# A change to a kernel

A Trainium2 kernel in raw Bass. Each change is traced through the code before it is run; then its result is given, and at the end why.

## The inputs

From the reference program:

~~~python
D_MODEL = 1024
BATCH = 1
SEQ = 512
DEPTH = 2
N_MIXERS = 2
HEAD_DIM = 64
A_Q_HEADS = 12
A_KV_HEADS = 4
A_GROUP = A_Q_HEADS // A_KV_HEADS
WINDOW = 128
BLOCK = 128
SPAN = BLOCK + 2 * WINDOW
B_HEADS = 12
GRID_W = 64
NB_ROWS_MAX = 8
NB_COLS = 16
MEM_HEADS = 4
MEM_LEN = 256
N_BUCKETS = 32
MAX_DISTANCE = 128
D_FF = -(-8 * D_MODEL // (3 * 256)) * 256
RMS_EPS = 1e-6
A_IN = (A_Q_HEADS + 2 * A_KV_HEADS + MEM_HEADS) * HEAD_DIM
B_IN = (3 * B_HEADS + MEM_HEADS) * HEAD_DIM
MIX_WIDTH = (A_Q_HEADS + MEM_HEADS) * HEAD_DIM
NEG = -1e30
DEPTH_2 = 1
CHUNK = 64
RWKV_HEAD_DIM = 64
RWKV_WIDTH = D_MODEL
RWKV_HEADS = RWKV_WIDTH // RWKV_HEAD_DIM
CONV_WIDTH = D_MODEL
CONV_KERNEL = 31
DECAY_LORA = D_MODEL // 16
A_LORA = D_MODEL // 16
V_LORA = D_MODEL // 32
G_LORA = D_MODEL // 8
D_FF_2 = -(-8 * D_MODEL // (3 * 256)) * 256
N_IN_COLS = 3 * RWKV_WIDTH + 2 * CONV_WIDTH + 2 * D_MODEL
LN_EPS = 1e-5
GN_EPS = 64e-5
_drawn_inputs = setup_inputs
def setup_inputs(seed=0):
    out = dict(first_inputs(seed))
    for name, value in second_inputs(seed + 1).items():
        if name != "x":
            out[name + "_2"] = value
    return out
def setup_inputs(seed=0):
    import zlib
    import numpy as np
    out = dict(_drawn_inputs(seed))
    spreads = {}
    factors = {'sink_a': 8.0,
     'post_ffn_norm_2': 3.04,
     'decay_w1_2': 3.373,
     'decay_w2_2': 3.676,
     'gn_w_2': 4.063,
     'gn_b_2': 48.262,
     'conv_b_2': 8.0,
     'conv_ln_b_2': 36.916,
     'conv_ln_w_2': 5.798}
    for name, (base, spread) in spreads.items():
        noise = np.random.default_rng([zlib.crc32(name.encode()), seed]).standard_normal(out[name].shape)
        drawn = base * np.exp(spread * noise) if base else spread * noise
        out[name] = __import__('jax').numpy.asarray(drawn.astype(out[name].dtype))
    for name, factor in factors.items():
        out[name] = (out[name] * factor).astype(out[name].dtype)
    return out
~~~

## The kernel

This version passes the check below. Parts that the changes do not touch are left out, as marked.

~~~python
import numpy as np
import concourse.bass as bass
from concourse import mybir
from contextlib import ExitStack
P = 128
D = 1024
KD = D // P
TOK = 512
NT = TOK // P
HD = 64
HEADS = 12
MEM = 256
# ... lines 13 to 21 left out
SPAN_A = 384
SPAN_B = 256
GRID_R, GRID_C = 8, 64
# ... lines 25 to 35 left out
def constants():
# ... lines 37 to 60 left out
    c["out_of_window"] = np.tile(np.where(np.abs(rel) > 128, np.float32(NEG), np.float32(0)), (HEADS, 1))
# ... lines 62 to 85 left out
CONST_SHAPES = {k: v.shape for k, v in constants().items()}
# ... lines 87 to 94 left out
def build(nc, t, out, scratch):
# ... lines 96 to 99 left out
    with ctx:
# ... lines 101 to 104 left out
        sg = Signals()
        base = 16512
        cursor = [base]
        def at(name, shape, offset, dt=f32):
            return nc.alloc_sbuf_tensor_at(name, shape, dt, offset=offset)
        def take(name, shape, dt=f32):
            n = 4 * int(np.prod(shape[1:]))
            o = cursor[0]
            cursor[0] = o + (n + 31) // 32 * 32
            return at(name, shape, o, dt)
# ... lines 115 to 121 left out
        sinks = take("sinks", [P, HEADS])
# ... lines 123 to 157 left out
        vtok = at("vtok", [P, 5, HEADS * HD], big + 28672)
        bias_a = at("bias_a", [P, HEADS, SPAN_A], big + 44032)
        bias_b = at("bias_b", [P, HEADS, 3, SPAN_B], big + 44032)
        so = big + 44032 + 36864
        score = at("score", [P, 4, 388], so)
        pT = at("pT", [P, 3, SPAN_A], so + 6208)
        tok_out = at("tok_out", [P, 2, 8, HD], so + 6208 + 4608)
        rpb_raw = at("rpb_raw", [P, HEADS, 8, 32], so)
# ... lines 166 to 170 left out
        table_s = at("table_s", [32, HEADS], so + 2048)
        oow_s = at("oow_s", [HEADS, 512], so + 2112)
        tvec_s = at("tvec_s", [HEADS, 512], so + 4160)
# ... lines 174 to 184 left out
        for n, shape in (("lab_eye", [P, RH, 2 * C]), ("triT", [P, RH, 2 * C]), ("lak", [P, 2, RH, C]),
                         ("mrbk", [P, 2, RH, C])):
            wk[n] = at("wk_" + n, shape, o)
# ... lines 188 to 236 left out
        l = linear("q0", 2)
# ... lines 238 to 270 left out
        L = {}
        panels = []
        g = 0
        for l in linears:
            l.p0, l.g0 = len(panels), g
# ... lines 276 to 287 left out
        hh, hl = sg["h_hi_ready"], sg["h_lo_ready"]
        def units(layer):
            lst = []
            for tile in range(8):
                for e in range(2):
                    for blk in range(NT):
# ... lines 294 to 302 left out
                        elif layer == 0:
# ... lines 304 to 311 left out
                            u["bias"] = bias_a[:, head, c0:c0 + u["w"]]
# ... lines 313 to 334 left out
        U = {0: units(0), 1: units(1)}
        NU = 64
        memory_windows = [(i * P, P) for i in range(MEM // P)]
        V_WINDOWS = {"mv0": memory_windows, "mv1": memory_windows, "v0": [(i * P, P) for i in range(NT)],
                     "v1": [(0, 64), (64, 128), (192, 128), (320, 128), (448, 64)]}
        V_FIRST = {"mv0": 0, "mv1": 2, "v0": 4, "v1": 6, "end": 12}
        block = ctx.enter_context(nc.Block())
        loaded_at, count = [], [0] * 4
        for p, pan in enumerate(panels):
            count[p % 4] += 32 if pan.split else 16
            loaded_at.append(count[p % 4])
        lora = L["lora"]
        def freed(eng, g):
            eng.wait_ge(bank_free[g % 4], g // 4 + 1)
        products = []
        for j in range(NC // 2):
            products += [(k, j) for k in ("labT", "lakT", "mrbT", "mrkT", "v", "b_tok", "k_tok", "tri_first")]
            for l in range(1, 6):
                products += [("z", (j, l)), ("tri", (j, l)), ("triT", (j, l))]
                if l == 1:
                    products += [("lv", j)]
            for i in (2 * j, 2 * j + 1):
                products += [("x", i), ("u", i), ("ys", i)]
        product_at = {p: m for m, p in enumerate(products)}
        def side(block):
            return slice(64 * block, 64 * block + 64)
        def parts(kind, half, i, bank):
            hs = slice(8 * half, 8 * half + 8)
            src = ps[:, bank, :].rearrange("p (h n) -> p h n", n=C)
            if kind == "u":
                return [(wk["uv"][side(i % 2), i % 2, hs, :], src[side(i % 2)])]
            if kind in ("tri", "lv"):
                return [(wk[{"lv": "xx"}.get(kind, kind)][:, hs, :], src)]
            if kind == "triT":
                by_chunk = ps[:, bank, :].rearrange("p (c b s) -> p c b s", b=2, s=C)
                return [(wk["triT"][side(cb), 8 * half + e:8 * half + 8:2, C * cb:C * cb + C], by_chunk[side(e), :, cb, :])
                        for cb in range(2) for e in range(2)]
            name, other = {"v": ("uv", 1), "b_tok": ("bk", 0), "k_tok": ("bk", 1)}[kind]
            return [(wk[name][side(cb ^ other), cb, hs, :], src[side(cb)]) for cb in range(2)]
        bank_out = [sg[f"bank_out{i}"] for i in range(8)]
        def half_out(eng, kind, i, half):
            m = product_at[(kind, i)]
            eng.wait_ge(bank_out[2 * (m % 4) + half], m // 4 + 1)
        def product_out(eng, kind, i):
            half_out(eng, kind, i, 0)
            half_out(eng, kind, i, 1)
        vec_loads = []
        i = 0
        while i < len(VECS):
            name = VECS[i]
            cnt = VECS.count(name)
            if name == "r_k_2":
                rows = t[name][0].rearrange("(c e) n -> c (e n)", e=2)
            else:
                a = t[name] if len(t[name].shape) == 2 else t[name][0]
                rows = a.rearrange("v (c p) -> (v c) p", p=P)
            r0, done = i * KD, 0
            while done < cnt * KD:
                m = min(cnt * KD - done, P - (r0 + done) % P)
                vec_loads.append((vec_rows[(r0 + done) % P:(r0 + done) % P + m, (r0 + done) // P, :],
                                  rows[done:done + m, :]))
                done += m
            i += cnt
        taps_rows = t["conv_dw_2"][0].rearrange("v (c p) -> (v c) p", p=P)
        vec_loads.append((vec_rows[:, 2, :], taps_rows[0:P, :]))
        vec_loads.append((vec_rows[0:TAPS * KD - P, 3, :], taps_rows[P:TAPS * KD, :]))
        tmp_flat = [at(f"tmpf{i}", [P, TOK], h_off + 2112 * i)[:, :] for i in range(10)]
        out_s = at("out_s", [P, NT, D], big)
        conv_steps = [(c, s) for c0 in range(0, KD, 2) for s in range(TAPS) for c in (c0, c0 + 1)]
        T_GATE = KD * 5
        def scale_by_decay(dve, c):
            dve.wait_ge(sg["decay"], 3 * (c + 1))
            d = tmp[2 * (c % 2)]
            inv = tmp_flat[2 * (c % 2) + 1]
            r, kk = (u[:, c, :].rearrange("p (n t) -> p n t", t=C) for u in (u_r, u_kk))
            nc.vector.tensor_tensor(r, r, d[:, :, 1:C + 1], ALU.mult)
            dve.wait_ge(sg["b_ready"], c + 1)
            nc.vector.scalar_tensor_tensor(kk, kk, -1.0, d[:, :, 0:C], ALU.mult, ALU.mult)
            nc.vector.tensor_tensor(u_k[:, c, :], u_k[:, c, :], inv, ALU.mult).then_inc(sg["k_tilde"], 1)
        @block.sync
# ... lines 415 to 437 stand in the diff
                    sp.dma_start(dst[:, :, 64:128], pan.src[1]).then_inc(loaded[p % 4], 16)
                else:
                    sp.dma_start(dst, pan.src).then_inc(loaded[p % 4], 16)
            for i in range(NT):
                sp.wait_ge(sg["out_ready"], 2 * i + 2)
                sp.dma_start(out[0, i * P:(i + 1) * P, :], out_s[:, i, :]).then_inc(sg["stored"], 16)
            sp.wait_ge(sg["stored"], 16 * NT)
        @block.gpsimd
        def _(pool):
            nxt = [0]
            def split_lo(upto):
                while nxt[0] < min(upto, len(panels)):
                    p = nxt[0]
                    pan = panels[p]
                    if pan.scale is not None:
                        pool.wait_ge(loaded[p % 4], loaded_at[p])
                        for k in range(KD):
                            for half in range(2):
                                mu = vec("mu_wag_2", k, half if pan.scale == "wa" else 2)
                                r = raw[:, p % 4, k, 64 * half:64 * half + 64]
                                last = nc.gpsimd.tensor_scalar(r, r, mu, None, ALU.mult)
                        last.then_inc(sg["raw_scaled"], 1)
                    pool.wait_ge(hi_done, p + 1)
                    if p >= 2:
                        pool.wait_ge(used, p - 1)
                    src, hi, lo = raw[:, p % 4, 0:pan.kc, :], w_hi[p % 2][:, 0:pan.kc, :], w_lo[p % 2][:, 0:pan.kc, :]
                    nc.gpsimd.tensor_tensor(lo, src, hi.bitcast(f32), ALU.subtract).then_inc(lo_done, 1)
# ... lines 465 to 481 stand in the diff
                ul = U[layer]
                def put_sink(i):
                    if i < NU and ul[i]["sink"] is not None:
                        if i >= 4:
                            pool.wait_ge(sg["t_done"], b0 + i - 3)
                        w = ul[i]["w"]
                        nc.gpsimd.tensor_copy(score[:, i % 4, w:w + 1], ul[i]["sink"]).then_inc(sg["sink_put"], 1)
                def widen(tile):
                    for e in range(2):
                        b, src = ul[8 * tile + 4 * e]["from"]
                        ins = nc.gpsimd.tensor_scalar(q_wide[:, e, tile, :], src, head_ones[:, 64 * b:64 * b + 1], None, ALU.mult)
                    ins.then_inc(sg["q_wide_ready"], 1)
                pool.wait_ge(used, last_reader[2 if layer == 0 else 5])
                for g in range(L[f"qm{layer}"].g0 + L[f"qm{layer}"].groups - 4, L[f"qm{layer}"].g0 + L[f"qm{layer}"].groups):
                    freed(pool, g)
                for i in range(NU):
                    if i % 8 == 0:
                        widen(i // 8)
                    put_sink(i)
            added = [0]
            def add_residual(name, src):
                split_lo(L[name].p1 + 2)
                for c in range(KD):
                    added[0] += 1
                    pool.wait_ge(sg["post_scaled"], added[0])
# ... lines 507 to 513 stand in the diff
            add_residual("down0", h_out)
            split_lo(L["qm1"].p1 + 2)
            attention(1)
            add_residual("out1", mix_out)
            split_lo(L["gu1"].p1)
            add_residual("down1", h_out)
            split_lo(lora.p0 + 2)
            pool.wait_ge(sg["x_new"], 8 * 5)
            pool.dma_start(scratch["x"], x_res[:, :, :]).then_inc(sg["x_out"], 16)
            for n in ("lora", "conv_in"):
                split_lo(L[n].p1)
            split_lo(L["z"].p0 + 1)
            for c in range(2 * KD):
                split_lo(L["z"].p0 + c + 2)
                freed(pool, L["z"].g0 + c)
                pool.dma_start(scratch["z"][c], z_t[c % 2]).then_inc(sg[f"z_out{c % 2}"], 16)
            split_lo(L["rkv"].p1)
            split_lo(L["conv_out"].p0 + 2)
            for par in range(2):
                pool.wait_ge(sg[f"z_out{par}"], 16 * KD)
            for c in range(KD):
                split_lo(L["conv_out"].p0 + c + 2)
                if c >= 2:
                    freed(pool, L["conv_out"].g0 + c - 2)
                pool.dma_start(gate_t[c % 2], scratch["z"][KD + c]).then_inc(sg[f"zc_in{c % 2}"], 16)
                if c >= 1:
                    freed(pool, L["conv_out"].g0 + c - 1)
                    pool.dma_start(scratch["conv"][c - 1], z_t[(c - 1) % 2]).then_inc(sg[f"conv_part_out{(c - 1) % 2}"], 16)
            freed(pool, L["conv_out"].g0 + KD - 1)
            pool.dma_start(scratch["conv"][KD - 1], z_t[(KD - 1) % 2]).then_inc(sg[f"conv_part_out{(KD - 1) % 2}"], 16)
            split_lo(L["rwkv_out"].p0 + 2)
            pool.wait_ge(used, L["conv_out"].p1)
            pool.dma_start(w2_wide[0:64, :], t["decay_w2_2"][0]).then_inc(sg["w2a2_loaded"], 16)
            pool.dma_start(a2_wide[64:128, :], t["a_2_2"][0]).then_inc(sg["w2a2_loaded"], 16)
            pool.dma_start(starts[:, :], t["chunk_starts"]).then_inc(sg["w2a2_loaded"], 16)
            for c in range(KD):
                pool.wait_ge(sg["rk_ready"], c + 1)
                nc.gpsimd.tensor_tensor(u_b[:, c, :], u_b[:, c, :], u_kk[:, c, :], ALU.mult).then_inc(sg["b_ready"], 1)
                pool.wait_ge(sg["bonus_v"], c + 1)
                pool.dma_start(scratch["bonus"][c], tmp_flat[4 + c % 2]).then_inc(sg[f"bonus_out{c % 2}"], 16)
            pool.wait_ge(sg["b_ready"], KD)
            for c in range(KD):
                pool.wait_ge(sg["decay"], 3 * (c + 1))
                nc.gpsimd.tensor_tensor(u_b[:, c, :], u_b[:, c, :], tmp_flat[2 * (c % 2) + 1], ALU.mult
                                        ).then_inc(sg["b_tilde"], 1)
            for par in range(2):
                pool.wait_ge(sg[f"bonus_out{par}"], 16 * KD // 2)
            pool.wait_ge(sg["w_sig"], KD)
            pool.wait_ge(sg["b_tilde"], KD)
            pool.wait_ge(sg["k_tilde"], KD)
            pool.dma_start(g2[:, :], t["g_2_2"][0]).then_inc(sg["g2_loaded"], 16)
            nc.gpsimd.memset(wk["lab_eye"][:, :, :], 0.0)
            nc.gpsimd.memset(wk["triT"][:, :, :], 0.0).then_inc(sg["cleared"], 1)
            for j in range(NC // 2):
                for half in range(2):
                    half_out(pool, "labT", j, half)
                    for cb in range(2):
                        w = wk["lab_eye"][side(cb), half::2, C * cb:C * cb + C]
                        ins = nc.gpsimd.tensor_tensor(w, w, masks[side(cb), M_EYE:M_EYE + 1, :].broadcast_to([64, 8, C]), ALU.add)
                    ins.then_inc(sg["lab_eye"], 1)
                pool.wait_ge(sg["lab_eye"], 2 * j + 2)
                for half in range(2):
                    for cb in range(2):
                        b = (side(cb), slice(8 * half, 8 * half + 8), slice(C * cb, C * cb + C))
                        ins = nc.gpsimd.tensor_tensor(wk["triT"][b], wk["lab_eye"][b],
                                                      masks[side(cb), M_UP:M_UP + 1, :].broadcast_to([64, 8, C]), ALU.mult)
                    ins.then_inc(sg["triT_first"], 1)
            product_out(pool, "ys", NC - 1)
            for c in range(KD):
                pool.dma_start(u_v[:, c, :], scratch["bonus"][c]).then_inc(sg["bonus_in"], 16)
            pool.wait_ge(sg["x_out"], 16)
            pool.dma_start(x_res[:, :, :], scratch["x"]).then_inc(sg["x_in_again"], 16)
            for par in range(2):
                pool.wait_ge(sg[f"conv_part_out{par}"], 16 * KD // 2)
            for c in range(KD):
                pool.dma_start(u_kk[:, c, :], scratch["z"][c]).then_inc(sg["merge_in"], 16)
                pool.dma_start(u_b[:, c, :], scratch["conv"][c]).then_inc(sg["merge_in"], 16)
            split_lo(L["rwkv_out"].p1)
            split_lo(L["out2"].p1)
            pool.wait_ge(sg["x_in_again"], 16)
# ... lines 594 to 597 left out
        def _(act):
# ... lines 599 to 605 left out
            def split_hi(upto):
                while nxt[0] < min(upto, len(panels)):
                    p = nxt[0]
                    pan = panels[p]
                    if pan.scale is not None:
                        act.wait_ge(sg["raw_scaled"], 1 + (p > lora.p0 + 2))
# ... lines 612 to 618 left out
            def groups(name):
                l = L[name]
                for i in range(l.groups):
                    last = l.p0 + (i + 1) * l.per_group
# ... lines 623 to 651 left out
            def prenorm_late(version, x_count, gain, name):
# ... lines 653 to 658 left out
                split_hi(L[name].p0 + 4)
                std()
            def evac_squares(name, dst, sq, permuted=False):
                for i, b in groups(name):
                    src, d, q = ps[:, b, :], dst[:, i, :], sq[:, i, :]
                    if permuted:
                        src = src.rearrange("p (c r) -> p r c", r=GRID_R)
# ... lines 666 to 752 left out
            act.dma_start(sinks[:, :], bass.AP(t["sink_a"].tensor, t["sink_a"].offset, [[0, P], [1, HEADS]])
# ... lines 754 to 759 left out
            values("mv0", MEM)
# ... lines 761 to 764 left out
            copy_out("mk1", lambda i: mkT[:, 1, i, :])
            values("mv1", MEM)
            prenorm(2, 0, lambda c: vec("norm_mix_pre", c, 0))
            copy_out("q0", lambda i: qT[:, i, :], HD ** -0.5)
# ... lines 769 to 774 left out
            prenorm_late(4, 8, lambda c: vec("norm_ffn_pre", c, 0), "gu0")
# ... lines 776 to 886 left out
        def _(dve):
# ... lines 888 to 919 left out
            def low(version, src, gain=None, width=TOK):
                for c in range(KD):
                    dve.wait_ge(hh, KD * version + c + 1)
                    a, hi, lo = src[:, c, 0:width], h_hi[:, c, 0:width].bitcast(f32), h_lo[:, c, 0:width]
                    if gain:
                        nc.vector.scalar_tensor_tensor(lo, a, gain(c), hi, ALU.mult, ALU.subtract).then_inc(hl, 1)
                    else:
                        nc.vector.tensor_tensor(lo, a, hi, ALU.subtract).then_inc(hl, 1)
            def low_of_chunk(version, src, gain, c):
                dve.wait_ge(hh, KD * version + c + 1)
                nc.vector.scalar_tensor_tensor(h_lo[:, c, :], src[:, c, :], gain(c), h_hi[:, c, :].bitcast(f32),
                                               ALU.mult, ALU.subtract).then_inc(hl, 1)
# ... lines 932 to 947 left out
            def prenorm(post, version, gain, permuted=False):
# ... lines 949 to 951 left out
                for c in range(KD + 1):
                    if c < KD:
                        a, b, o = x_res[:, c, :], ps[:, 5, :], h_sq[:, c, :]
                        if permuted:
                            a, b = (v.rearrange("p (r c) -> p c r", c=GRID_C) for v in (a, b))
                            o = o.rearrange("p (c r) -> p c r", r=GRID_R)
# ... lines 958 to 960 left out
            def ffn(post, version, gain, tag):
# ... lines 962 to 973 left out
                for f in range(KF):
                    g = l.g0 + 2 * f
                    dve.wait_ge(used, l.p0 + 2 * f + 1)
# ... lines 977 to 981 left out
                    dve.wait_ge(used, l.p0 + 2 * f + 2)
                    nc.vector.tensor_tensor(hid[:, f % 2, :], ps[:, (g + 1) % 4, :], spread_s[:, :], ALU.mult
                                            ).then_inc(bank_free[(g + 1) % 4], 1)
                    freed(dve, g + 1)
                    dve.wait_ge(sg["silu_ready"], n["gate"])
                    nc.vector.tensor_tensor(hid[:, f % 2, :], hid[:, f % 2, :], silu[:, f % 2, :], ALU.mult
                                            ).then_inc(sg["hid_ready"], 1)
                low_of(KF - 1)
                n["hid"] += KF
            def attention(layer):
                b0 = NU * layer
                v0 = 3 if layer == 0 else 6
                ul = U[layer]
                def normalise(tile):
                    k = tile % 2
                    dve.wait_ge(sg["pv_done"], b0 + 8 * tile + 8)
                    link(nc.vector.reciprocal(row_sum[:, k, :], row_sum[:, k, :]))
                    nc.vector.tensor_tensor(tok_out[:, k, :, :], ps[:, 6 + k, :].rearrange("p (u d) -> p u d", d=HD),
                                            row_sum[:, k, :].unsqueeze(2).broadcast_to([P, 8, HD]), ALU.mult
                                            ).then_inc(sg["o_norm"], 1)
                def output(tile):
                    dve.wait_ge(hh, KD * v0 + tile + 1)
                    nc.vector.tensor_tensor(h_lo[:, tile, :], ps[:, 6 + tile % 2, :],
                                            h_hi[:, tile, :].bitcast(f32), ALU.subtract).then_inc(hl, 1)
                sinks_put = 0
                for i, u in enumerate(ul):
                    b = i % 4
                    dve.wait_ge(sg["s_done"], b0 + i + 1)
                    if i >= 4:
                        dve.wait_ge(sg["t_done"], b0 + i - 3)
                    if u["bias"] is None:
                        nc.vector.tensor_reduce(row_max[:, b:b + 1], ps[:, i % 3, 0:u["w"]], AX.X, ALU.max,
                                                negate=True).then_inc(sg["max_done"], 1)
                    else:
                        link(nc.vector.tensor_tensor(score[:, b, 0:u["w"]], ps[:, i % 3, 0:u["w"]], u["bias"], ALU.add))
                        w = u["w"]
                        if u["sink"] is not None:
                            sinks_put += 1
                            dve.wait_ge(sg["sink_put"], sinks_put)
                            w += 1
                        nc.vector.tensor_reduce(row_max[:, b:b + 1], score[:, b, 0:w], AX.X, ALU.max,
                                                negate=True).then_inc(sg["max_done"], 1)
                    if i % 8 == 5 and i > 8:
                        normalise(i // 8 - 1)
                    if i % 8 == 1 and i > 16:
                        output(i // 8 - 2)
                output(6)
                normalise(7)
                output(7)
            nc.vector.memset(vec_rows[:, :, :], 0.0).then_inc(sg["rows_clear"], 1)
            dve.wait_ge(sg["load_t"], 1)
            nc.vector.tensor_copy(vecs[:, :], ps[:, 4, :]).then_inc(sg["vecs_ready"], 1)
            for c in range(KD):
                dve.wait_ge(sg["load_t"], c + 2)
                nc.vector.tensor_copy(memT[:, c, :], ps[:, 4 + (c + 1) % 4, 0:MEM]).then_inc(sg["mem_t_copied"], 1)
            for c in range(KD):
                dve.wait_ge(sg["load_t"], c + 10)
                nc.vector.tensor_copy(x_res[:, c, :], ps[:, 4 + (c + 9) % 4, :]).then_inc(sg["x_new"], 1)
            dve.wait_ge(sg["vecs_ready"], 1)
            for i in range(3):
                v = (V0["mu_rkv_2"] + i) * KD
                nc.vector.tensor_scalar(omu[:, i, :], vecs[:, v:v + KD], -1.0, 1.0, ALU.mult, ALU.add)
            v = V0["k_a_2"] * KD
            nc.vector.tensor_scalar(omu[:, 3, :], vecs[:, v:v + KD], -1.0, 1.0, ALU.mult, ALU.add
                                    ).then_inc(sg["omu_ready"], 1)
            dve.wait_ge(sg["tvec_done"], 1)
            nc.vector.tensor_tensor(tvec_s[:, :], ps[0:HEADS, 7, :], oow_s[:, :], ALU.add).then_inc(sg["tvec_ready"], 1)
            steps = from_squares()
            for c in range(KD):
                steps(c)
                if c:
                    dve.wait_ge(sg["sum_step"], n["step"])
                    nc.vector.tensor_tensor(mem_sq[:, 0, :], mem_sq[:, 0, :], mem_sq[:, c, :], ALU.add
                                            ).then_inc(sg["sum_step"], 1)
                    n["step"] += 1
            rstd(q=MEM // NT)
            spread()
            for c in range(KD):
                nc.vector.tensor_tensor(mem_t[:, c, :], memT[:, c, :], ps[:, 5, 0:MEM], ALU.mult
                                        ).then_inc(sg["t_ready"], 1)
# ... lines 1062 to 1073 stand in the diff
                        bias_b[:, h2, ty, :].rearrange("p (j r) -> p j r", r=8),
                        rpb_raw[:, h2, :, :].rearrange("p r j -> p j r"),
                        grid_mask[:, ty, :].rearrange("p (j r) -> p j r", r=8), ALU.add)
            link(last)
            attention(1)
            ffn(("out1", mix_out, mix_sq, lambda c: vec("norm_mix_post", c, 1)), 7, lambda c: vec("norm_ffn_pre", c, 1), "1")
            prenorm(("down1", h_out, h_sq, lambda c: vec("norm_ffn_post", c, 1)), 8, lambda c: vec("pre_mix_norm_2", c))
            for i in range(2):
                g = L["lora"].g0 + 2 * i
                dve.wait_ge(used, L["lora"].p0 + 2 * i + 2)
                freed(dve, g + 1)
                if i:
                    dve.wait_ge(sg["lora_ready"], 1)
                nc.vector.tensor_tensor(lora_t[1], ps[:, g % 4, :], lora_t[0], ALU.subtract).then_inc(bank_free[g % 4], 1)
                freed(dve, g)
                nc.vector.tensor_tensor(lora_t[1][:, 1:TOK], lora_t[1][:, 1:TOK], lora_t[0][:, 0:TOK - 1], ALU.add
                                        ).then_inc(sg["lora_sum"], 1)
            taken = [0]
            def conv(count):
                for _ in range(count):
                    k = taken[0]
                    if k >= len(conv_steps):
                        return
                    c, s = conv_steps[k]
                    if s == 0:
                        freed(dve, L["conv_in"].g0 + 2 * c + 1)
                        nc.vector.tensor_scalar(u_kk[:, c, :], u_w[:, c, :], tap(TAPS - 1, c), vec("conv_b_2", c),
                                                ALU.mult, ALU.add).then_inc(sg["conv_step"], 1)
                    else:
                        dve.wait_ge(sg["conv_step"], k - 1)
                        nc.vector.scalar_tensor_tensor(u_kk[:, c, s:TOK], u_w[:, c, 0:TOK - s], tap(TAPS - 1 - s, c),
                                                       u_kk[:, c, s:TOK], ALU.mult, ALU.add).then_inc(sg["conv_step"], 1)
                    taken[0] += 1
            for c in range(KD):
                g = L["conv_in"].g0 + 2 * c + 1
                freed(dve, g - 1)
                dve.wait_ge(used, L["conv_in"].p0 + 2 * c + 2)
                nc.vector.tensor_tensor(u_w[:, c, :], ps[:, g % 4, :], gate_t[c % 2], ALU.mult
                                        ).then_inc(bank_free[g % 4], 1)
                if c % 2:
                    conv(18)
            conv(100)
            dve.wait_ge(sg["omu_ready"], 1)
            for i in range(3 * KD):
                which, c = i // KD, i % KD
                g = L["rkv"].g0 + i
                u = (u_r, u_k, u_v)[which]
                dve.wait_ge(sg["rkv_own_part"], i + 1)
                nc.vector.scalar_tensor_tensor(u[:, c, 1:TOK], ps[:, g % 4, 0:TOK - 1], vec("mu_rkv_2", c, which),
                                               u[:, c, 1:TOK], ALU.mult, ALU.add).then_inc(bank_free[g % 4], 1)
                conv(4)
            conv(len(conv_steps))
            for c in range(1, KD):
                dve.wait_ge(sg["conv_step"], len(conv_steps))
                dve.wait_ge(sg["sum_step"], n["step"])
                nc.vector.tensor_tensor(u_w[:, 0, :], u_kk[:, 0, :] if c == 1 else u_w[:, 0, :], u_kk[:, c, :], ALU.add
                                        ).then_inc(sg["sum_step"], 1)
                n["step"] += 1
            n["sum"] += 1
            dve.wait_ge(sg["sums_done"], n["sum"])
            nc.vector.tensor_scalar(q4[:, 2, :], ps[0:NT, 4, 0:P], 1.0 / D, None, ALU.mult).then_inc(sg["row_ready"], 1)
            spread()
            for c in range(KD):
                nc.vector.tensor_tensor(u_kk[:, c, :], u_kk[:, c, :], ps[:, 5, :], ALU.subtract
                                        ).then_inc(sg["conv_centered"], 1)
            sum_chunks(u_w, from_squares())
            rstd(EPS_LN)
            spread()
            for c in range(KD):
                nc.vector.tensor_tensor(u_kk[:, c, :], u_kk[:, c, :], ps[:, 5, :], ALU.mult
                                        ).then_inc(sg["conv_scaled"], 1)
            low(9, u_w)
            for c in range(KD):
                g = L["conv_out"].g0 + c
                dve.wait_ge(used, L["conv_out"].p0 + c + 1)
                dve.wait_ge(sg[f"zc_in{c % 2}"], 16 * (c // 2 + 1))
                if c >= 2:
                    dve.wait_ge(sg[f"conv_part_out{c % 2}"], 16 * (c // 2))
                nc.vector.tensor_tensor(z_t[c % 2], ps[:, g % 4, :], gate_t[c % 2], ALU.mult).then_inc(bank_free[g % 4], 1)
            nc.vector.memset(w2_wide[64:128, :], 0.0)
# ... lines 1154 to 1196 left out
            def mask(i, r):
                return masks[r, i:i + 1, :].broadcast_to([r.stop - r.start, 8, C])
            for m, (kind, i) in enumerate(products):
                banks = (2 * (m % 4), 2 * (m % 4) + 1)
                for half in range(2):
# ... lines 1202 to 1224 left out
                    elif kind == "ys":
                        for e in range(2):
                            s = state[side(e), :, HD * e:HD * e + HD]
                            link(nc.vector.tensor_tensor(s, s, heads(bank, side(e)), ALU.add))
                            ins = nc.vector.tensor_tensor(s, s, decay_end[side(e), :, i:i + 1].broadcast_to([64, KD, C]),
# ... lines 1230 to 1257 left out
            for c in range(KD):
                g = L["rwkv_out"].g0 + c
                dve.wait_ge(used, L["rwkv_out"].p0 + c + 1)
# ... lines 1261 to 1272 left out
        def _(pe):
# ... lines 1274 to 1303 left out
            def project(name, width=TOK, between=None):
                l = L[name]
                for i in range(l.groups):
# ... lines 1307 to 1309 left out
                    for q in range(l.per_group):
                        p = l.p0 + i * l.per_group + q
# ... lines 1312 to 1315 left out
                        for k in range(pan.kc):
                            if l.version is not None:
                                if i == 0:
                                    pe.wait_ge(hh, KD * l.version + k + 1)
                                    pe.wait_ge(hl, KD * l.version + k + 1)
# ... lines 1321 to 1337 left out
            def attention(layer):
# ... lines 1339 to 1351 left out
                for i in range(NU + 4):
# ... lines 1353 to 1363 left out
                    if 0 <= k < NU:
# ... lines 1365 to 1368 left out
                        for j, (off, m, _) in enumerate(u["v"]):
                            last = nc.tensor.transpose(ps[0:m, 3 + k % 3, j * P:(j + 1) * P],
                                                       score[:, k % 4, off:off + m], ident[:, :])
                        last.then_inc(sg["t_done"], 1)
                    k = i - 4
                    if k >= 0:
                        u = ul[k]
                        pe.wait_ge(sg["pt_ready"], b0 + k + 1)
                        if k % 8 == 0 and u["tile"] >= 2:
                            pe.wait_ge(hl, KD * v0 + u["tile"] - 1)
                        c0 = (2 * u["blk"] + u["e"]) * HD
                        for j, (off, m, v) in enumerate(u["v"]):
# ... lines 1381 to 1434 left out
            nc.tensor.matmul(ps[0:HEADS, 7, :], table_s[:, :], hot_s[:, :], start=True, stop=True
# ... lines 1436 to 1443 left out
            project("q0")
# ... lines 1445 to 1571 left out
                                    nc.tensor.matmul(ps[:, y_bank, c * C:(c + 1) * C], state[:, c, :], u_r[:, c, tk],
                                                     start=(c == 0), stop=False)
                            half_out(pe, "x", i, half)
                            half_out(pe, "triT", (j, 5), half)
                            half_out(pe, "lv", j, half)
                            for h in h_of:
                                last = nc.tensor.matmul(ps[side(cb), bank, (h % 8) * C:(h % 8 + 1) * C],
                                                        wk["triT"][:, h, C * cb:C * cb + C], wk["xx"][:, h, :],
                                                        start=True, stop=True)
                        else:
                            product_out(pe, "u", i)
                            for k2 in (("v", "b_tok", "k_tok"), ("mrbT", "mrkT"))[half]:
                                product_out(pe, k2, j)
                            for h in range(RH):
                                c, e = h // 2, h % 2
                                dst = ps[side(e), bank, c * C:(c + 1) * C]
                                if half == 0:
                                    last = nc.tensor.matmul(dst, wk["bk"][:, cb, h, :], wk["uv"][:, cb, h, :], start=True, stop=True)
                                else:
                                    last = nc.tensor.matmul(dst, wk["uv"][:, cb, h, :], wk["mrbk"][:, cb, h, :],
                                                            start=False, stop=(c == KD - 1))
                    last.then_inc(sg["product_done"], 1)
            for m in range(len(products) - 4, len(products)):
                product_out(pe, *products[m])
            pe.wait_ge(sg["g2_loaded"], 16)
            def gate(c):
                nc.tensor.matmul(ps[:, c % 4, :], g2[:, c * P:(c + 1) * P], lora_g[:, :], start=True, stop=True
                                 ).then_inc(sg["gate_done"], 1)
            for c in range(KD + 2):
                if 2 <= c < 6:
                    gate(c - 2)
                if c < KD:
                    if c >= 2:
                        pe.wait_ge(sg["y_centered"], c - 1)
                    nc.tensor.matmul(ps[:, 4 + c % 2, :], head_ones[:, :], u_r[:, c, :], start=True, stop=True
                                     ).then_inc(sg["y_sums"], 1)
                if c >= 2:
                    k = c - 2
                    pe.wait_ge(sg["y_sq"], k + 1)
                    if k >= 2:
                        pe.wait_ge(sg["y_var"], k - 1)
                    nc.tensor.matmul(ps[:, 6 + k % 2, :], head_ones[:, :], u_k[:, k, :], start=True, stop=True
                                     ).then_inc(sg["y_sq_sums"], 1)
            for c in range(4, KD):
                pe.wait_ge(sg["t_ready"], T_GATE + c - 3)
                gate(c)
            pe.wait_ge(sg["t_ready"], T_GATE + KD)
            project("rwkv_out")
            project("out2")
            residual(u_k)
            ffn("2")
            pe.wait_ge(sg["x_new"], 7 * KD)
            all_freed("down2")
            for i in range(2 * NT):
                for q in range(4):
                    c = 4 * (i % 2) + q
                    last = nc.tensor.transpose(ps[:, i, q * P:(q + 1) * P], x_res[:, c, (i // 2) * P:(i // 2 + 1) * P],
                                               ident[:, :])
                last.then_inc(sg["out_t"], 1)
NAMES = ["x", "mem", "w_in_a", "sink_a", "w_in_b", "t5_table", "w_mem_kv", "w_out", "w_gu", "w_down",
         "norm_mix_pre", "norm_mix_post", "norm_mem", "norm_ffn_pre", "norm_ffn_post", "pre_mix_norm_2",
         "post_mix_norm_2", "pre_ffn_norm_2", "post_ffn_norm_2", "w_in_2", "mu_rkv_2", "mu_wag_2", "decay_w0_2",
         "decay_w1_2", "decay_w2_2", "a_0_2", "a_1_2", "a_2_2", "g_1_2", "g_2_2", "k_k_2", "k_a_2", "r_k_2",
         "gn_w_2", "gn_b_2", "w_rwkv_out_2", "conv_dw_2", "conv_b_2", "conv_ln_w_2", "conv_ln_b_2",
         "w_conv_out_2", "w_out_2", "ffn_w_gate_2", "ffn_w_up_2", "ffn_w_down_2"]
def kernel(**inputs):
    import concourse.bacc as bacc
    from concourse.bass_utils import run_bass_kernel_spmd
    nc = bacc.Bacc("TRN2", target_bir_lowering=False, num_devices=1)
    f32 = mybir.dt.float32
    arrays, t = {}, {}
    for name in NAMES:
        arrays["in_" + name] = np.ascontiguousarray(inputs[name])
    for name, a in constants().items():
        arrays["in_" + name] = a
    for name, a in arrays.items():
        t[name[3:]] = nc.dram_tensor(name, a.shape, f32, kind="ExternalInput").ap()
    rpb = np.ascontiguousarray(inputs["rpb_b"]).reshape(-1)
    padded = np.zeros(rpb.size + 32, np.float32)
    padded[16:-16] = rpb
# ... lines 1652 to 1658 stand in the diff
    build(nc, t, out, scratch)
    r = run_bass_kernel_spmd(nc, [arrays], core_ids=[0])
    return r.results[0]["out"]
~~~

## The check

Each version is built for the chip and then run in the instruction-level simulator with its race detector on. The run must end, and the outputs must be finite and agree with the reference within bounds. A version can fail by a data race, a semaphore race, a deadlock, NaN or inf, wrong values, a read of memory that it has not written, or a refusal by the build. The simulator fills memory that was never written with NaN and refuses most reads of bytes that still belong to an earlier tile.

## Change 1, to the kernel above

~~~diff
--- before.py
+++ after.py
@@ -415,23 +415,44 @@
         def _(sp):
             rp = scratch["rpb_rows"]
             n_rpb = rp.shape[1]
-            sp.dma_start(rp, bass.AP(t["rpb"].tensor, t["rpb"].offset, [[0, 16], [1, n_rpb]])
-                         ).then_inc(sg["rpb_copied"], 16)
+            window = HEADS * 8 * 31
             for p, pan in enumerate(panels):
                 if p >= 4:
                     sp.wait_ge(lo_done, p - 3)
+                if p == L["mk1"].p0:
+                    sp.wait_ge(sg["tvec_ready"], 1)
+                    sp.dma_start(scratch["tvec"], tvec_s[:, None, :].broadcast_to([HEADS, 16, 512])
+                                 ).then_inc(sg["tvec_out"], 16)
+                if p == L["q0"].p0 + 4:
+                    sp.wait_ge(sg["tvec_out"], 16)
+                    sp.wait_ge(hl, 24)
+                    tv = scratch["tvec"]
+                    for b in range(8):
+                        sp.dma_start(bias_a[b:P:8, :, :],
+                                     bass.AP(tv.tensor, tv.offset + 127 - b, [[504, 16], [512 * 16, HEADS], [1, SPAN_A]])
+                                     ).then_inc(sg["bias_a_ready"], 16)
+                r = p - L["gu0"].p0 - 6
+                if r == 0:
+                    sp.dma_start(bass.AP(rp.tensor, rp.offset, [[n_rpb, 16], [window + 16, 9], [1, 16]]),
+                                 bass.AP(t["rpb"].tensor, t["rpb"].offset, [[0, 16], [0, 9], [1, 16]])
+                                 ).then_inc(sg["rpb_copied"], 16)
+                if 0 <= r < GRID_R:
+                    sp.dma_start(bass.AP(rp.tensor, rp.offset + r * (window + 16) + 16,
+                                         [[n_rpb, 16], [8 * 31, HEADS], [1, 8 * 31]]),
+                                 bass.AP(t["rpb"].tensor, t["rpb"].offset + 16 + (7 - r) * 31,
+                                         [[0, 16], [15 * 31, HEADS], [1, 8 * 31]])
+                                 ).then_inc(sg["rpb_copied"], 16)
                 r = p - L["q1"].p0 - 4
                 if r == 0:
                     sp.wait_ge(used, L["down0"].p1)
-                    sp.wait_ge(sg["rpb_copied"], 16)
+                    sp.wait_ge(sg["rpb_copied"], 16 * 9)
                     sp.dma_start(grid_mask[:, :, :], t["grid_mask"].rearrange("p (a b) -> p a b", a=3)
                                  ).then_inc(sg["rpb_loaded"], 16)
                 if 0 <= r < GRID_R:
-                    for h2 in range(HEADS):
-                        off = rp.offset + 16 + h2 * 15 * 31 + (7 - r) * 31 + 7
-                        sp.dma_start(rpb_raw[r:P:8, h2, :, :],
-                                     bass.AP(rp.tensor, off, [[n_rpb - 1, 16], [31, 8], [1, 32]])
-                                     ).then_inc(sg["rpb_loaded"], 16)
+                    sp.dma_start(rpb_raw[r:P:8, :, :, :].rearrange("p h i j -> p (h i) j"),
+                                 bass.AP(rp.tensor, rp.offset + r * (window + 16) + 16 + 7,
+                                         [[n_rpb - 1, 16], [31, HEADS * 8], [1, 32]])
+                                 ).then_inc(sg["rpb_loaded"], 16)
                 dst = raw[:, p % 4, 0:pan.kc, :]
                 if pan.split:
                     sp.dma_start(dst[:, :, 0:64], pan.src[0]).then_inc(loaded[p % 4], 16)
@@ -465,17 +486,6 @@
                     nxt[0] += 1
             for n in ("mk0", "mv0", "mk1", "mv1", "q0", "k0", "v0"):
                 split_lo(L[n].p1)
-                if n == "mv0":
-                    pool.wait_ge(sg["tvec_ready"], 1)
-                    pool.dma_start(scratch["tvec"], tvec_s[:, None, :].broadcast_to([HEADS, P, 512])
-                                   ).then_inc(sg["tvec_out"], 16)
-                if n == "q0":
-                    pool.wait_ge(sg["tvec_out"], 16)
-                    pool.wait_ge(hl, 16)
-                    tv = scratch["tvec"]
-                    pool.dma_start(bias_a[:, :, :],
-                                   bass.AP(tv.tensor, tv.offset + 127, [[511, P], [512 * P, HEADS], [1, SPAN_A]])
-                                   ).then_inc(sg["bias_a_ready"], 16)
             split_lo(L["qm0"].p1 + 2)
             def attention(layer):
                 b0 = NU * layer
@@ -507,7 +517,6 @@
                     nc.gpsimd.tensor_tensor(x_res[:, c, :], x_res[:, c, :], src[:, c, :], ALU.add
                                             ).then_inc(sg["x_new"], 1)
             pool.wait_ge(sg["sink_loaded"], 16)
-            pool.wait_ge(sg["tvec_out"], 16)
             attention(0)
             add_residual("out0", mix_out)
             split_lo(L["gu0"].p1)
@@ -1062,12 +1071,12 @@
             low(0, mem_t, lambda c: vec("norm_mem", c, 0), MEM)
             low(1, mem_t, lambda c: vec("norm_mem", c, 1), MEM)
             prenorm(None, 2, lambda c: vec("norm_mix_pre", c, 0))
-            dve.wait_ge(sg["bias_a_ready"], 16)
+            dve.wait_ge(sg["bias_a_ready"], 16 * 8)
             attention(0)
             ffn(("out0", mix_out, mix_sq, lambda c: vec("norm_mix_post", c, 0)), 4, lambda c: vec("norm_ffn_pre", c, 0), "0")
             prenorm(("down0", h_out, h_sq, lambda c: vec("norm_ffn_post", c, 0)), 5,
                     lambda c: vec("norm_mix_pre", c, 1), permuted=True)
-            dve.wait_ge(sg["rpb_loaded"], 16 * 97)
+            dve.wait_ge(sg["rpb_loaded"], 16 * 9)
             for h2 in range(HEADS):
                 for ty in range(3):
                     last = nc.vector.tensor_tensor(
@@ -1652,7 +1661,7 @@
     arrays["in_rpb"] = padded
     t["rpb"] = nc.dram_tensor("in_rpb", padded.shape, f32, kind="ExternalInput").ap()
     scratch = {}
-    for name, shape in (("tvec", (HEADS, P, 512)), ("rpb_rows", (16, padded.size)), ("x", (P, KD, TOK)), ("z", (2 * KD, P, TOK)),
+    for name, shape in (("tvec", (HEADS, 16, 512)), ("rpb_rows", (16, 8 * (HEADS * 8 * 31 + 16) + 16)), ("x", (P, KD, TOK)), ("z", (2 * KD, P, TOK)),
                         ("conv", (KD, P, TOK)), ("bonus", (KD, P, TOK))):
         scratch[name] = nc.dram_tensor("scratch_" + name, shape, f32, kind="Internal").ap()
     out = nc.dram_tensor("out", (1, TOK, D), f32, kind="ExternalOutput").ap()
~~~

### Trace

1. Hunks in order.
   - SP start: the `rpb` copy is removed. `window = HEADS * 8 * 31` is added.
   - At `mk1.p0`: a wait on `tvec_ready`, then the write of `scratch["tvec"]`, now 16 copies.
   - At `q0.p0 + 4`: waits on `tvec_out` and `hl` 24, then eight DMAs into `bias_a`.
   - At `gu0.p0 + 6` to `+13`: nine `rpb_copied` DMAs into the reshaped `rpb_rows`.
   - At `q1.p0 + 4` onward: the wait becomes 16*9, with one `rpb_raw` DMA per `r`.
   - Pool: both tvec blocks and the `tvec_out` wait before `attention(0)` are gone.
   - DVE: `bias_a_ready` becomes 128, `rpb_loaded` becomes 144.
   - Scratch shapes: tvec (12, 16, 512), rpb_rows (16, 8*(2976+16)+16).

2. Skew of `bias_a`. Partition p = 8a + b should read position 127 - p of its head's row. The new offset is `127 - b` + 504a = 512a + (127 - 8a - b), which is copy a at position 127 - p.
   - p=0 reads 127..510 of copy 0.
   - p=67 (a=8, b=3) reads 60..443 of copy 8.
   - p=127 (a=15, b=7) reads 0..383 of copy 15.
   
   The head stride 512*16 equals the new shape's. The largest index is 127 + 7560 + 90112 + 383 = 98182, below 98304. The values equal the old ones, and every read stays inside one copy.

3. Tvec write and its RAW. The source is 12 partitions with a step-0 middle dimension of 16, and the destination is (12, 16, 512), so the shapes match. Its issue follows `sp.wait_ge(sg["tvec_ready"], 1)`. The reads follow `sp.wait_ge(sg["tvec_out"], 16)`, and one DMA feeds that semaphore. The Trainium skill's DMA page says two DMAs of one queue are not ordered and that the full increment means landed data. That full wait is present.

4. Can SP hang at `mk1.p0`? `tvec_ready` comes from DVE after `load_t` copies and `tvec_done`, before memory normalisation. PE's `mk0` product needs `hl` values that DVE writes only after the tvec add, so `tvec_done` cannot sit behind a projection. The add needs no weight panel. The loads of `oow_s` and its neighbours are in left-out lines, but the printed SP queue carried none of them. Act cannot be waiting for a panel this late beforehand: w_hi has two slots, so such panels need `used` to advance, which needs `hl`. No cycle appears.

5. Can SP hang at `q0.p0 + 4`? `low(0)`, `low(1)` and `prenorm(None, 2)` give 8 + 8 + 8 = 24, all before DVE's `bias_a_ready` wait. Does reaching 24 need panel `q0.p0 + 4` or later? Pool's low split of that panel waits `used` >= `q0.p0 + 3`, and PE's `q0` project waits for version 2, `KD * 2 + 8` = 24, in its first group. Consumption of q0 panels thus already sits behind 24, and panels through `q0.p0 + 3` are issued before the wait. Act's hidden slot wait must match the two-slot ring. Progress holds.

6. What does `bias_a` overwrite, and is 24 enough? Formerly the write followed `split_lo(L["q0"].p1)`, which implied q0 products underway. The range is big+44032 to big+62464, since 12*384*4 = 18432. `vtok` is 5*768*4 = 15360 from big+28672, ending exactly at 44032. Temporary inputs of the normalisations that may share it are read by DVE no later than its low pass, and each such pass waits on `hh` first, so act's read is done too. At 24 every read of these three versions has finished. PE reads `h_hi` and `h_lo` afterwards, not those temporaries. The exact placement of the memory temporaries is in left-out lines; no printed buffer conflicts.

7. The removed `tvec_out` wait. `tvec_s` occupies so+4160 to so+6208, inside `score` (4*388*4 = 6208), and Pool's `put_sink(2)` writes slot 2 there without a `t_done` wait. Is the tvec DMA's read still ordered before it? SP waits `tvec_out` before issuing panel `q0.p0 + 4`. Act's hi split of that panel follows its load, and Pool's `split_lo` up to `L["q0"].p1` waits for `hi_done` of it before `attention(0)`. The completion therefore reaches Pool transitively. DVE writes score after `bias_a_ready`, issued after the same wait, and act has passed the panel loads. The overlap is ordered.

8. `rpb_rows` layout. window = 2976, pitch 2992, row 8*2992 + 16 = 23952. Gap DMA: starts at 2992k for k = 0..8, last 23936..23951, ending exactly at the row. Window r writes 2992r+16 to 2992r+2991, as 12 runs of 248. Gaps and windows are disjoint and together cover every element. Source for head 11, r=0: 16 + 217 + 5115 + 248 = 5596, below 5612. `rpb_copied` gets 1 + 8 = 9 increments of 16, which is 144.

9. `rpb_raw` reads. Position in row a is 2992r + 23 - a + 31(8h+i) + j.
   - Lowest: r=0, a=15 gives 8, in gap 0.
   - Middle: r=3, a=7, h=5, i=2, j=0 gives 8976 + 16 + 31*42 = 10294; data index 1302 in the window is head 5, row 4+2 of the table, column 0. The old address was h*465 + (4+2)*31 + 0: the same element.
   - Highest: r=7, a=0 gives 20944 + 23 + 2945 + 31 = 23943, in gap 8.
   
   All are written.

10. Do out-of-row values differ? Column index 7 - a + j ranges over -8..38, while a table row has 31 columns. At i=0 or i=7 the spill now lands in another head's row or a zero gap, not the adjacent table row. These columns have no bias entry; the old read supplied a neighbouring row's unrelated value for them too, so the added `grid_mask` must exclude them. A finite value plus -1e30 stays -1e30 in fp32, and the gap is zeros from `padded[0:16]`, so nothing is NaN.

11. Counts and placement. `rpb_loaded`: grid_mask 1 plus 8 DMAs = 9, matching 16*9. `bias_a_ready`: 8*16 = 128 matches. gu0 has 2*22 = 44 panels, so +13 exists and precedes q1. The merge `(h i)` has strides 256 and 32 with i=8, hence a single step. Each rpb_raw DMA has 1536 runs over 16 partitions, far below 65,535 per engine. Partition steps of 8 stay in dim 0. The `rpb_raw` write still waits on `used` at `down0.p1`.

12. Weighing. Addresses, coverage, counts and progress all close. The riskiest new access is the earlier `bias_a` write, closed by `sp.wait_ge(hl, 24)`; next is the score overlap, closed by SP's `tvec_out` wait ahead of panel `q0.p0 + 4`. Remaining doubt is in the left-out placements. The forecast is a pass.

Verdict before the run: it passes the check (chance of passing: 87 in 100).

### Result

The version passed the check. It also gave the right result on a Trainium2 chip.

## Why change 1 passed

A near version failed with a data race:

~~~text
RaceCondition: Single-core race (core 0)
WRITE(pre_sq_94) without proper synchronization with prior op WRITE(bias_a_86) that updates bias_a_ready to 16, but this WRITE only waited on bias_a_ready >= 0. The prior op is SDMA packets on HWDGE queue of SP (qSPDynamicHW) engines 0,1,2,3,4,5,6,7,8,9,10,11,12,13,14,15 (#13 on engine 0).
Prior Instruction I-174 :  SP DMACopy wait:S[h_lo_ready]>=16 out=[dt.float32@bias_a_86_set:[[36864, 16], [384, 12], [1, 384]]] in=[dt.float32@scratch_tvec_set+127:[[504, 16], [8192, 12], [1, 384]]] queue=qSPDynamicHW mode=Copy oob_is_err=True cce_op=AluOpType.bypass single_packet=False ant_dge_precooked=False  update:S[bias_a_ready]+=16
[cut]
~~~

From that version to this one:

~~~diff
--- before.py
+++ after.py
@@ -424,7 +424,7 @@
                     sp.dma_start(scratch["tvec"], tvec_s[:, None, :].broadcast_to([HEADS, 16, 512])
                                  ).then_inc(sg["tvec_out"], 16)
-                if p == L["q0"].p0 + 2:
+                if p == L["q0"].p0 + 4:
                     sp.wait_ge(sg["tvec_out"], 16)
-                    sp.wait_ge(hl, 16)
+                    sp.wait_ge(hl, 24)
                     tv = scratch["tvec"]
                     for b in range(8):
~~~

The weak point is the early `bias_a` load, which SP now issues before panel `q0.p0 + 4`. `sp.wait_ge(hl, 24)` holds it. Versions 0, 1 and 2 each add 8 to `hl`. The last 8 come from the low pass of `prenorm(None, 2, ...)`, after its squares have been written and summed, so 24 means that normalisation is finished with its temporaries.

The near version issued at `q0.p0 + 2` with `sp.wait_ge(hl, 16)`, which proves only the two memory versions. Its message names I-174, waiting on `h_lo_ready` >= 16 and writing `bias_a_86`, against a later write of `pre_sq_94` that waited on `bias_a_ready` >= 0. The `pre_sq` placement is in left-out lines. The message shows the overlap, and that write is likely the square pass of prenorm version 2.

The deciding rule is from the message: a write over a DMA's destination must be ordered with that DMA. Code supplies the order through `hl`. Which of the two edits matters was not run separately. By the code it is the 24, since neither reaching panel `q0.p0 + 2` nor reaching `q0.p0 + 4` implies 24.

The first kernel also waited for only 16, but after `split_lo` had reached `L["q0"].p1`, whose `used` waits already imply 24.

The trace in hindsight. The forecast was right. Steps 5 and 6 decided it: 8 + 8 + 8 = 24, reached without panel `q0.p0 + 4`, and late enough that the shared temporaries are finished.

Step 6 is false in "no printed buffer conflicts". `bias_b` is printed at the same `big + 44032`, with 12*3*256*4 = 36864 bytes. It is harmless, because DVE writes it only after `attention(0)`.

Step 6 left the placement of the temporaries open. The near message settles that `pre_sq` overlaps `bias_a`. Step 4 and step 5's "Act's hidden slot wait must match" rested on left-out lines, and the passing run shows no hang. Step 10 inferred the content of `grid_mask`, and the right values on the chip support it.

To carry over. When a DMA into a buffer that shares bytes with normalisation temporaries is moved earlier on another queue, recount its semaphore threshold. The threshold, or what the new position implies, must cover the last version that uses those bytes before the load, since the old position may have implied more than the old number.
